# A change to a kernel

A Trainium2 kernel in Tile. Each change is traced through the code before it is run; then its result is given, and at the end why.

## The inputs

From the reference program:

~~~python
D_MODEL = 2048
BATCH = 1
SEQ = 512
DEPTH = 1
CHUNK = 64
LEFT_CHUNKS = 8
BAND = LEFT_CHUNKS + 1
MIX_WIDTH = D_MODEL
ATTN_WIDTH = MIX_WIDTH // 2
POOL_WIDTH = MIX_WIDTH - ATTN_WIDTH
HEAD_DIM = 128
N_HEADS = ATTN_WIDTH // HEAD_DIM
REL_CLIP = 128
POOL_WINDOWS = (2, 4, 8, 16)
N_POOL_GROUPS = len(POOL_WINDOWS)
POOL_GROUP = POOL_WIDTH // N_POOL_GROUPS
IN_WIDTH = 3 * ATTN_WIDTH + POOL_WIDTH
D_FF = 5632
CONV_WIDTH = 3
NORM_EPS = 1e-6
kernel_name = "hybrid_chunked_attn_multiscale_pool_convffn"
_drawn_inputs = setup_inputs
def setup_inputs(seed: int = 0) -> dict:
    key = jax.random.key(seed)
    ks = jax.random.split(key, 16)
    f32 = jnp.float32
    nrm = lambda k, shape, s: jax.random.normal(k, shape, f32) * s
    gain = lambda k, n: 1.0 + 0.02 * jax.random.normal(k, (DEPTH, n), f32)
    return {
        "x": nrm(ks[0], (BATCH, SEQ, D_MODEL), 1.0),
        "pre_mix_g": gain(ks[1], D_MODEL),
        "w_in": nrm(ks[2], (DEPTH, D_MODEL, IN_WIDTH), D_MODEL ** -0.5),
        "rel_bias": nrm(ks[3], (DEPTH, N_HEADS, 2 * REL_CLIP + 1), 0.1),
        "pool_w": nrm(ks[4], (DEPTH, N_POOL_GROUPS, POOL_GROUP, POOL_GROUP), POOL_GROUP ** -0.5),
        "pool_scale": gain(ks[5], POOL_WIDTH),
        "w_o": nrm(ks[6], (DEPTH, MIX_WIDTH, D_MODEL), MIX_WIDTH ** -0.5),
        "post_mix_g": gain(ks[7], D_MODEL),
        "pre_ffn_g": gain(ks[8], D_MODEL),
        "w_up": nrm(ks[9], (DEPTH, D_MODEL, 2 * D_FF), D_MODEL ** -0.5),
        "conv_w": nrm(ks[10], (DEPTH, CONV_WIDTH, 2 * D_FF), CONV_WIDTH ** -0.5),
        "conv_b": nrm(ks[11], (DEPTH, 2 * D_FF), 0.01),
        "w_down": nrm(ks[12], (DEPTH, D_FF, D_MODEL), D_FF ** -0.5),
        "post_ffn_g": gain(ks[13], D_MODEL),
    }
def setup_inputs(seed=0):
    import zlib
    import numpy as np
    out = dict(_drawn_inputs(seed))
    spreads = {}
    factors = {'pre_mix_g': 3.249,
     'rel_bias': 5.425,
     'pool_scale': 3.342,
     'post_mix_g': 3.428,
     'pre_ffn_g': 3.434,
     'conv_b': 6.831,
     'post_ffn_g': 4.813}
    for name, (base, spread) in spreads.items():
        noise = np.random.default_rng([zlib.crc32(name.encode()), seed]).standard_normal(out[name].shape)
        drawn = base * np.exp(spread * noise) if base else spread * noise
        out[name] = __import__('jax').numpy.asarray(drawn.astype(out[name].dtype))
    for name, factor in factors.items():
        out[name] = (out[name] * factor).astype(out[name].dtype)
    return out
~~~

## The kernel

This version passes the check below. Parts that the changes do not touch are left out, as marked.

~~~python
import math
from contextlib import ExitStack, nullcontext
import concourse.bass as bass
import concourse.tile as tile
from concourse import mybir
from concourse._compat import with_exitstack
from concourse.masks import make_identity
F32 = mybir.dt.float32
F32R = mybir.dt.float32r
AF = mybir.ActivationFunctionType
ALU = mybir.AluOpType
AX = mybir.AxisListType
P = 128
S = 512
D = 2048
NT = S // P
KD = D // P
CHUNK = 64
HEADS = 8
DH = 128
ATTN = HEADS * DH
WINDOWS = (2, 4, 8, 16)
F = 5632
KF = F // P
EPS = 1e-6
WARM = 9
NU = KF // 2
PLAIN = 3
CU = 4
AHEAD = 3
ADD4 = True
SCALE = 1.0 / math.sqrt(DH)
PAD = 16
WIDE = S + 64
V_PREMIX = 0
V_PREFFN = V_PREMIX + KD
V_PSCALE = V_PREFFN + KD
V_CONV = V_PSCALE + 8
V_ALL = V_CONV + 4 * 2 * KF
def f32(ap):
    return ap.bitcast(F32)
def rows(w, r0, c0, a, b):
    return w[r0:r0 + a * P, c0:c0 + b].rearrange("(a p) c -> p a c", p=P)
class Weights:
    def __init__(self, specs, load, ahead):
        self.specs, self.load, self.ahead, self.tiles, self.used = specs, load, ahead, [], 0
    def prefetch(self, n=None):
        upto = min(len(self.specs), self.used + (self.ahead if n is None else n))
        while len(self.tiles) < upto:
            self.tiles.append(self.load(*self.specs[len(self.tiles)]))
    def get(self, name, ahead=None):
        assert self.specs[self.used][0] == name, (self.specs[self.used][0], name)
        self.used += 1
        self.prefetch(0)
        self.prefetch(ahead)
        tile_, self.tiles[self.used - 1] = self.tiles[self.used - 1], None
        return tile_
@with_exitstack
def encoder_layer(ctx: ExitStack, tc: tile.TileContext, x, xT, vecs, rel, post_mix, post_ffn,
# ... lines 60 to 62 left out
    const = ctx.enter_context(tc.tile_pool(name="const", bufs=1))
    phase = ctx.enter_context(ExitStack())
    big = phase.enter_context(tc.tile_pool(name="big", bufs=1))
    mixing = ctx.enter_context(ExitStack())
    acc = mixing.enter_context(tc.tile_pool(name="acc", bufs=1))
    psum = ctx.enter_context(tc.tile_pool(name="psum", bufs=8, space=bass.MemoryType.PSUM))
    dram = ctx.enter_context(tc.tile_pool(name="dram", bufs=1, space=bass.MemoryType.DRAM))
    def place(pool, n):
        pool.tile([P, n // 4], F32, tag="place", bufs=1, name="place")
    place(const, 224)
    def bank(name):
        return psum.tile([P, 512], F32, tag="ps", name=name)
    def acc8(name, which, dt=F32):
        return acc.tile([P, 2048], dt, tag="acc" + which, bufs=2, name=name)
    def raw4(name):
        return big.tile([P, 1024], F32, tag="raw", bufs=5, name=name)
    def w4(name):
        return big.tile([P, 1024], F32R, tag="w4", bufs=8, name=name)
    vec = const.tile([P, V_ALL], F32, name="vec")
    nc.sync.dma_start(vec[:, :V_CONV], vecs[:, :V_CONV])
    ident = const.tile([P, P], F32, name="ident")
    make_identity(nc, ident)
    ones = const.tile([P, 1], F32, name="ones")
    nc.vector.memset(ones, 1.0)
    early = const.tile([P, P], F32, name="early")
    nc.vector.memset(early, 0.0)
    table = const.tile([P, 1], F32, name="table")
    nc.scalar.activation(table, ones, AF.Copy)
    mhalf = const.tile([P, NT], F32, name="mhalf")
    nc.vector.memset(mhalf, -0.5)
    idle = bank("idle")
    for _ in range(WARM):
        nc.tensor.matmul(idle[:, :P], early, early, start=True, stop=True)
    def col(v, i):
        return vec[:, v + i:v + i + 1]
    def split(hi, lo, src, scale=None):
        if scale is None:
            rounded = nc.scalar.activation(hi, src, AF.Copy)
            nc.vector.tensor_sub(lo, src, f32(hi))
        else:
            rounded = nc.scalar.activation(hi, src, AF.Copy, scale=scale)
            nc.vector.scalar_tensor_tensor(lo, src, scale, f32(hi), op0=ALU.mult, op1=ALU.subtract)
        split.last = rounded.ins
        return rounded.ins
    def load_w(name, src, a, b):
        n = a * b
        raw, hi, lo = raw4(name + "r"), w4(name + "h"), w4(name + "l")
        load_w.last = nc.sync.dma_start(raw[:, :n].rearrange("p (a b) -> p a b", a=a), src).ins
        split(hi[:, :n], lo[:, :n], raw[:, :n])
        return tuple(v[:, :n].rearrange("p (a b) -> p a b", a=a) for v in (hi, lo))
    def mm3(ps, l, r, first, last):
        nc.tensor.matmul(ps, l[0], r[0], start=first, stop=False)
        nc.tensor.matmul(ps, l[0], r[1], start=False, stop=False)
        nc.tensor.matmul(ps, l[1], r[0], start=False, stop=last)
    def mm2(ps, l, pair, first, last, onto):
        n = pair.shape[-1]
        nc.tensor.matmul(ps.rearrange("p (a b) -> p a b", a=2), l[0], pair, start=first, stop=False,
                         skip_group_check=onto)
        nc.tensor.matmul(ps[:, :n], l[1], pair[:, 0, :], start=False, stop=last, skip_group_check=onto)
    def new_pair(name, a, b):
        return big.tile([P, 2, a, b], F32R, tag="hT", bufs=4, name=name)
    def new_hT(name):
        return [new_pair(f"{name}{i}", 4, S) for i in range(4)]
    def blk(hT, kb, sl=slice(None)):
        return tuple(hT[kb // 4][:, part, kb % 4, sl] for part in range(2))
    def part(w, *idx):
        return tuple(v[(slice(None),) + idx] for v in w)
    def token_sums(ps, squares):
        for t in range(NT):
            nc.tensor.matmul(ps[:, t:t + 1], squares[:, t * P:(t + 1) * P], ones, start=True, stop=True)
    def rstd(r, ssq):
        nc.vector.tensor_scalar(r, ssq, 1.0 / D, EPS, op0=ALU.mult, op1=ALU.add)
        nc.gpsimd.tensor_tensor(r, r, mhalf[:, :r.shape[-1]], op=ALU.pow)
    def spread(ps, r):
        for t in range(NT):
            nc.tensor.transpose(ps[:, t * P:(t + 1) * P], r[:, t:t + 1].to_broadcast([P, P]), ident)
    def halves(name, w, c0, a, b):
        n = KD // a
        return [(f"{name}_{i}", rows(w, i * a * P, c0, a, b), a, b) for i in range(n)]
    def head_cols(what, h):
        return {"q": 0, "k": ATTN, "u": 3 * ATTN}[what] + h * P
    def qk_specs(h):
        return halves(f"q{h}", w_in, head_cols("q", h), 8, P), halves(f"k{h}", w_in, head_cols("k", h), 8, P)
    def v_specs(i):
        return halves(f"v{i}", w_in, 2 * ATTN + i * 512, 2, 512)
    def pm_spec(g):
        return [(f"pm{g}", pool_w[g].rearrange("(a p) c -> p a c", p=P), 2, 256)]
    WO = 1, 7, 2, 5, 6, 3, 4
    wo_sum = {i: [dram.tile([P, 8, 512], F32, name=f"wt{i}{cc}") for cc in range(2)] for i in (7, 5, 6, 4)}
    def wo_block(cc, j, l):
        cs = slice(l * D // 2 + cc * 512, l * D // 2 + (cc + 1) * 512)
        return w_o[j * 1024:(j + 1) * 1024, cs].rearrange("(k p) n -> p k n", p=P)
    def wo_specs(i, cc):
        whole = wo_sum[i][cc] if i in wo_sum else wo_block(cc, *{1: (0, 0), 2: (1, 0), 3: (1, 1)}[i])
        parts = [slice(2 * k, 2 * k + 2) for k in range(4)]
        return [(f"wo{i}_{cc}_{k}", whole[:, sl, :], 2, 512)
                for k, sl in enumerate(parts)]
    specs = v_specs(0)
    for h in range(1, HEADS):
# ... lines 162 to 180 left out
    first_sum = {i: [dram.tile([P, CU, S], F32, name=f"t{i}{cc}") for cc in range(2)] for i in (5, 7, 6, 4)}
    def first_block(cc, j, l):
        cs = slice(l * D // 2 + cc * S, l * D // 2 + (cc + 1) * S)
        return w_down[:2 * P * CU, cs].rearrange("(u j p) n -> p u j n", j=2, p=P)[:, :, j, :]
    def sums_in_dram():
        def copy(dest, source):
            with tc.issue_after(load_w.last):
                nc.sync.dma_start(dest, source)
        def add(dest, source):
            nc.gpsimd.dma_start(dest, source, accum_op=ALU.add)
        def wo_step(step, i, at):
            for cc in range(2):
                source = wo_block(cc, *at) if type(at) is tuple else wo_sum[at][cc]
                for k in range(2):
                    sl = slice(4 * k, 4 * k + 4)
                    step(wo_sum[i][cc][:, sl, :], source[:, sl, :])
                    yield
        for step, i, at in ((copy, 7, (1, 1)), (add, 7, (0, 1)), (copy, 5, (0, 0)), (add, 5, (0, 1)),
                            (copy, 6, 5), (add, 6, (1, 1)), (copy, 4, 6), (add, 4, (1, 0))):
            yield from wo_step(step, i, at)
        for step, i, at in ((copy, 5, (0, 0)), (add, 5, (0, 1)), (copy, 7, (1, 1)), (copy, 6, 5),
                            (add, 7, (0, 1)), (add, 6, (1, 1)), (copy, 4, 6), (add, 4, (1, 0))):
            for cc in range(2):
                step(first_sum[i][cc], first_block(cc, *at) if type(at) is tuple else first_sum[at][cc])
                yield
    sums_step = sums_in_dram()
    RR = const.tile([P, 2, S], F32, name="RR")
    R = RR[:, 0, :]
    rt = const.tile([P, NT], F32, name="rt")
    xt = [acc8(f"xT{i}", "AABB"[i]).rearrange("p (a b) -> p a b", a=4) for i in range(4)]
    hT = new_hT("hT")
    first = {}
    for s in [s for pair in zip(*qk_specs(0)) for s in pair]:
        first[s[0]] = raw4(s[0] + "r"), w4(s[0] + "h"), w4(s[0] + "l")
    ps0 = {what: bank(what + "0") for what in "qk"}
    chunks = {0: 1, 1: 3, 4: 4, 8: 4, 12: 4}
    for kb in range(KD):
        i, o = divmod(kb, 8)
        nc.sync.dma_start(xt[kb // 4][:, kb % 4, :], xT[kb * P:(kb + 1) * P, :])
        for what in "qk":
            if kb in chunks:
                raw, hi, lo = first[f"{what}0_{i}"]
                sl = slice(o * P, (o + chunks[kb]) * P)
                nc.sync.dma_start(raw[:, sl].rearrange("p (a b) -> p a b", b=P),
                                  rows(w_in, kb * P, head_cols(what, 0), chunks[kb], P))
                split(hi[:, sl], lo[:, sl], raw[:, sl])
        last_split = split(*blk(hT, kb), xt[kb // 4][:, kb % 4, :], col(V_PREMIX, kb))
        for what in "qk":
            _, hi, lo = first[f"{what}0_{i}"]
            sl = slice(o * P, (o + 1) * P)
            mm3(ps0[what], (hi[:, sl], lo[:, sl]), blk(hT, kb), kb == 0, kb == KD - 1)
# ... lines 232 to 234 left out
    def mix(kb):
        return mixT[kb // 4][:, kb % 4, :]
    with tc.tile_pool(name="p1", bufs=2, reuse_waits="tile") as p1:
        def t512(tag, dt=F32, bufs=2):
            return p1.tile([P, S], dt, tag=tag, bufs=bufs, name=tag)
# ... lines 240 to 249 left out
        recip = p1.tile([P, len(WINDOWS), PAD], F32, name="recip", bufs=1)
# ... lines 251 to 254 left out
        pth = p1.tile([P, 1408], F32R, tag="pth", bufs=1, name="pth")
        ptl = p1.tile([P, 1408], F32R, tag="ptl", bufs=1, name="ptl")
        PT_AT, PT_Q = (0, 512, 896, 1152), (0, P, 2 * P, 2 * P)
# ... lines 258 to 262 left out
        def keep(what, h, ps):
            f = t512("tmp")
            nc.vector.tensor_mul(f, ps, R)
            hi, lo = t512(what + "h", F32R), t512(what + "l", F32R)
            split(hi, lo, f)
            state[what, h] = hi, lo
        def project(name, between=None):
            ps = bank(name)
            for i in range(2):
                if i and between:
                    between()
                w = weights.get(f"{name}_{i}")
                for j in range(8):
                    kb = 8 * i + j
                    mm3(ps, part(w, j), blk(hT, kb), kb == 0, kb == KD - 1)
            return ps
        def head(what, h):
            keep(what, h, project(f"{what}{h}"))
        def v_group(i, between=None):
            ps = [bank(f"v{i}_{t}") for t in range(NT)]
            for c in range(8):
                w = weights.get(f"v{i}_{c}")
                for j in range(2):
                    kb = 2 * c + j
                    for t in range(NT):
                        mm3(ps[t], blk(hT, kb, slice(t * P, (t + 1) * P)), part(w, j), kb == 0, kb == KD - 1)
                if c == 3 and between:
                    between()
            return ps
        def v_keep(i, ps):
            vh, vl = (acc8(f"v{p}{i}", "B", F32R).rearrange("p (a b) -> p a b", a=NT) for p in "hl")
            for t in range(NT):
                split(vh[:, t, :], vl[:, t, :], ps[t], rt[:, t:t + 1])
            state["v"] = vh, vl
        def load_bias(h):
            state["bias", h] = t512("bias", bufs=1)
            nc.sync.dma_start(state["bias", h], rel[h])
        def scores(h):
# ... lines 301 to 307 left out
            for t in range(NT):
# ... lines 309 to 313 left out
                nm = p1.tile([P, 1], F32, tag="st", bufs=16, name="nm")
                nc.vector.tensor_reduce(nm, s[:, :n], axis=AX.X, op=ALU.max, negate=True)
                sm = p1.tile([P, 1], F32, tag="st", bufs=16, name="sm")
                nc.scalar.activation(s[:, :n], s[:, :n], AF.Exp, bias=nm, accum_out=sm)
                rs = p1.tile([P, 1], F32, tag="st", bufs=16, name="rs")
# ... lines 319 to 323 left out
        def turn(h):
            probs = [state.pop(("p", h, t)) for t in range(NT)]
            pts = [bank(f"pt{h}_{k}") for k in range(3)]
            pts = [pts[0], pts[1][:, P:], pts[2][:, 2 * P:], pts[1][:, :P]]
            for k in (0, 1, 3, 2):
                for t in range(k, NT):
                    nc.tensor.transpose(pts[k][:, (t - k) * P:(t - k + 1) * P],
                                        probs[t][:, k * P:(k + 1) * P], ident)
            for k in range(NT):
                n, at = S - k * P, PT_AT[k] + k * P - PT_Q[k]
                split(pth[:, at:at + n], ptl[:, at:at + n], pts[k])
        def values(h):
            ps = bank(f"a{h}")
            d = slice((h % 4) * DH, (h % 4 + 1) * DH)
            for k in range(NT):
                sl = slice(PT_AT[k], PT_AT[k] + S - PT_Q[k])
                mm3(ps[:, PT_Q[k]:], part(state["v"], k, d), (pth[:, sl], ptl[:, sl]), k == 0, k == NT - 1)
            nc.scalar.activation(mix(h), ps, AF.Copy)
        def pool_proj(g, j):
            pool_keep(g, j, project(f"u{2 * g + j}"))
        def pool_keep(g, j, ps):
            w = WINDOWS[g]
            u = p1.tile([P, WIDE], F32, tag="u", bufs=2, name="u")[:, :PAD + S]
# ... lines 347 to 349 left out
            while step < w:
                nxt = p1.tile([P, WIDE], F32, tag="us", bufs=2, name="us")[:, :PAD + S]
# ... lines 352 to 355 left out
            edge = p1.tile([P, PAD], F32, tag="uf", bufs=2, name="uf")
# ... lines 357 to 365 left out
        def pool_mix(g, keep_):
            w = weights.get(f"pm{g}")
            d = [state.pop(("pool", g, a)) for a in range(2)]
            for j in range(2):
                ps = bank(f"pm{g}_{j}")
                for a in range(2):
                    mm3(ps, part(w, a, slice(j * P, (j + 1) * P)), d[a], a == 0, a == 1)
                keep_(HEADS + 2 * g + j, ps, col(V_PSCALE, 2 * g + j))
        def keep_mix(kb, ps, scale):
            nc.scalar.activation(mix(kb), ps, AF.Copy, scale=scale)
# ... lines 376 to 379 left out
        def spread1():
            spread(psr, rt)
            nc.vector.tensor_copy(R, psr)
# ... lines 383 to 427 left out
        T = S // 2
        def half(k, t):
            return [mixT[2 * k + i][:, :, t * T:(t + 1) * T] for i in range(2)]
        def wo_left(name, k, t, tiles=None):
            if not tiles:
                pair = new_pair(name, 8, T)
                tiles = [pair[:, p] for p in range(2)]
            parts = tiles
            for i, v in enumerate(half(k, t)):
                split(*(w[:, 4 * i:4 * i + 4, :] for w in parts), v)
            return parts
        def wo_product(i, cc, left, between=None):
            ps = [bank(f"m{i}{cc}{t}") for t in range(2)]
            if cc:
                next(sums_step)
            for q in range(4):
                w = weights.get(f"wo{i}_{cc}_{q}")
                for j in range(2):
                    kb = 2 * q + j
                    for t in range(2):
                        mm3(ps[t], tuple(v[:, kb, t * P:(t + 1) * P] for v in left), part(w, j), kb == 0, kb == 7)
                if between:
                    between(q)
            return ps
# ... lines 452 to 459 left out
    x2d = [dram.tile([P, D], F32, name=f"x2d{t}") for t in range(2, NT)]
    with tc.tile_pool(name="p2", bufs=1, reuse_waits="tile") as p2:
        def rows2(name):
            return p2.tile([P, 2, D // 2], F32, tag=name, name=name)
        y16, y7 = rows2("y16"), rows2("y7")
        gain = p2.tile([P, D], F32, name="gain")
        nc.sync.dma_start(gain, post_mix[None, :].to_broadcast([P, D]))
        small = p2.tile([P, 64], F32, name="small")
# ... lines 468 to 471 left out
        def columns(cc):
            return slice(cc * 512, (cc + 1) * 512)
        def copy_out(y, cc, ps):
            for t in range(2):
                nc.scalar.activation(y[:, t, columns(cc)], ps[t], AF.Copy)
        def add_out(y, cc, ps, other=None):
            for t in range(2):
                nc.vector.tensor_add(y[:, t, columns(cc)], ps[t], (other or y)[:, t, columns(cc)])
        def square(v, total):
            junk = p2.tile([P, D // 2], F32, tag="junk", name="junk")
            nc.scalar.activation(junk[:, :v.shape[-1]], v, AF.Square, accum_out=total)
        def scaled(y, l, cs=slice(0, D // 2)):
            g = gain[:, l * D // 2 + cs.start:l * D // 2 + cs.stop]
            nc.vector.tensor_mul(y[:, :, cs], y[:, :, cs], g[:, None, :].to_broadcast([P, 2, cs.stop - cs.start]))
# ... lines 486 to 517 left out
        scaled(y22, 1)
        def finish(y, cc, ps, t0, l, at):
            add_out(y, cc, ps)
            for t in range(2):
                square(y[:, t, columns(cc)], ssq[:, t0 + t, at:at + 1])
            scaled(y, l, columns(cc))
        def norm(t0):
            r = rm[:, t0:t0 + 2, :]
            nc.vector.reduce_sum(r[:, :, 0], ssq[:, t0:t0 + 2, :], axis=AX.X)
            nc.vector.tensor_scalar(r[:, :, 0], r[:, :, 0], 1.0 / D, EPS, op0=ALU.mult, op1=ALU.add)
            nc.gpsimd.tensor_tensor(r[:, :, 0], r[:, :, 0], mhalf[:, :2], op=ALU.pow)
            nc.vector.tensor_scalar_mul(r[:, :, 1], r[:, :, 0], -1.0)
        xn = {}
        def load_x(t, tile_):
            xn[t] = tile_
            nc.sync.dma_start(xn[t], x[t * P:(t + 1) * P, :])
        def x2(t0, y, l, cs):
            for t in range(2):
                v = xn[t0 + t][:, l * D // 2 + cs.start:l * D // 2 + cs.stop]
                nc.vector.scalar_tensor_tensor(v, y[:, t, cs], rm[:, t0 + t, l:l + 1], v, op0=ALU.mult, op1=ALU.add)
        def keep_x(t0):
            for t in range(t0, t0 + 2):
                for l in range(2):
                    square(xn[t][:, l * D // 2:(l + 1) * D // 2], ssq2[:, t, l:l + 1])
                nc.sync.dma_start(x2d[t - 2] if t >= 2 else out[t * P:(t + 1) * P, :], xn[t])
        def turn_back(t0, pair):
            ps = bank(f"xt{t0}_{pair}")
            for k in range(2):
                kb = 2 * pair + k
                for t in range(2):
                    nc.tensor.transpose(ps[:, k * T + t * P:k * T + (t + 1) * P],
                                        xn[t0 + t][:, kb * P:(kb + 1) * P], ident)
            for k in range(2):
                kb = 2 * pair + k
                split(*blk(hT, kb, slice(t0 * P, t0 * P + T)), ps[:, k * T:(k + 1) * T], col(V_PREFFN, kb))
        whole = slice(0, D // 2)
        for cc in range(2):
            finish(y12, cc, wo_product(3, cc, s4), 0, 1, 1 + cc)
        norm(0)
        for t in range(2):
            load_x(t, acc8(f"x{t}", "B"))
        hT = new_hT("gT")
        ps4 = wo_product(4, 0, a22)
        x2(0, y11, 0, whole)
        x2(0, y12, 1, whole)
        finish(y21, 0, ps4, 2, 0, 1)
        def first_half(q):
            for i in range(2):
                turn_back(0, 2 * q + i)
        ps4 = wo_product(4, 1, a22, first_half)
        keep_x(0)
        for t in range(2):
            load_x(2 + t, p2.tile([P, D], F32, tag=("y11", "y12")[t], name=f"x{2 + t}"))
        finish(y21, 1, ps4, 2, 0, 2)
        norm(2)
        ups = [[bank(f"up0_{p}_{j}") for j in range(2)] for p in range(2)]
        gate_w = []
        def gate_part(q, t0):
            sl = slice(t0 * P, t0 * P + T)
            for kb in range(4 * q, 4 * q + 4):
                for j in range(2):
                    mm3(ups[0][j][:, sl], part(gate_w[q], j, slice(kb % 4 * P, (kb % 4 + 1) * P)), blk(hT, kb, sl),
                        kb == 0, kb == KD - 1)
        for q in range(4):
            gate_w.append(weights.get(f"w00_{q}", 3 - q))
            gate_part(q, 0)
        for q in range(5):
            if q < 4:
                x2(2, (y21, y22)[q // 2], q // 2, columns(q % 2))
                for i in range(2):
                    turn_back(2, 2 * q + i)
            if q:
                gate_part(q - 1, 2)
                weights.prefetch(q)
        keep_x(2)
        for q in range(4):
            w = weights.get(f"w10_{q}")
            for kb in range(4 * q, 4 * q + 4):
                for j in range(2):
                    mm3(ups[1][j], part(w, j, slice(kb % 4 * P, (kb % 4 + 1) * P)), blk(hT, kb),
                        kb == 0, kb == KD - 1)
        nc.vector.reduce_sum(total, ssq2, axis=AX.X)
        rstd(rt, total)
    mixing.close()
    NC = (NU - 2) // CU
    H, C = S // 2, D // 2
    gd = [[dram.tile([P, CU, 2, H], F32, name=f"gd{c}_{i}") for i in range(2)] for c in range(NC)]
    gd_last = [dram.tile([P, 2, S], F32, name=f"gd{u}") for u in (NU - 2, NU - 1)]
    sums = {n: dram.tile([2 * P, C], F32, name=f"sum{n}") for n in ("11", "16", "53", "74", "57")}
    place(ctx.enter_context(tc.tile_pool(name="place", bufs=1, side="right")), 224)
    summed = ctx.enter_context(ExitStack())
    sums_pool = summed.enter_context(tc.tile_pool(name="ps", bufs=1, side="right", reuse_waits="tile"))
    pr = None
    later, turns = {}, {}
    def right_tile(tag, name, dt=F32R):
        n = turns[tag] = turns.get(tag, -1) + 1
        if later and n % (2 + LATER[tag]) >= 2:
            return later[tag](name, dt)
        return pr.tile([P, CU, S], dt, tag=tag, bufs=2, name=name)
    LATER = {"raw1": 1, "wh": 2, "wl": 1}
    def raw1(name, dt=F32):
        return right_tile("raw1", name, dt)
    def right(c, cc):
        def load(j, l):
            b = later["raw2"](f"b{j}{l}") if j else raw1(f"b{j}{l}")
            r, cs = 256 * CU * c, slice(l * C + cc * S, l * C + (cc + 1) * S)
            nc.sync.dma_start(b, w_down[r:r + 256 * CU, cs].rearrange(
                "(u j p) n -> p u j n", j=2, p=P)[:, :, j, :])
            return b
        b = {}
        order = yield
        while True:
            i = order
            if c == 0:
                v = first_right(cc, i, raw1 if ORDER0.index((cc, i)) % 5 < 3 else later["raw2"])
            else:
                for jl in {1: (11, 12), 7: (22,), 2: (21,)}.get(i, ()):
                    b[jl] = load(jl // 10 - 1, jl % 10 - 1)
# ... lines 636 to 644 left out
            hi, lo = right_tile("wh", "bh"), right_tile("wl", "bl")
            split(hi, lo, v)
            order = yield hi, lo
    def first_right(cc, i, ring):
        v = ring(f"t{i}")
        source = first_sum[i][cc] if i in first_sum else first_block(cc, *{1: (0, 0), 2: (1, 0), 3: (1, 1)}[i])
        with tc.issue_after(first_right.last) if first_right.last else nullcontext():
            first_right.last = nc.sync.dma_start(v, source).ins
        return v
    first_right.last = None
    ORDER = 1, 5, 7, 6, 2, 3, 4
    LAST = 1, 2, 5, 7, 6, 3, 4
    ORDER0 = ((0, 1), (1, 1), (0, 2), (1, 2), *((cc, i) for i in (5, 6, 3, 7, 4) for cc in range(2)))
    DEST = {1: "16", 5: "57", 7: "57", 6: "16", 2: "11", 3: "53", 4: "74"}
    ADDED = {2: 1, 3: 5, 4: 7}
    kept, begun = {}, set()
    def multiply(l, r):
        ps = [bank(f"p{t}") for t in range(2)]
        for u in range(CU):
            for t in range(2):
                mm3(ps[t], part(l, u, slice(t * P, (t + 1) * P)), part(r, u), u == 0, u == CU - 1)
        return ps
    def keep_product(c, cc, i, ps):
        if i in ADDED:
            v = before = kept.pop((cc, ADDED[i]))
            if (c, i) == (0, 2):
                v = later["part"]("part")
            for t in range(2):
                nc.vector.tensor_add(v[:, t, :], ps[t], before[:, t, :])
        else:
            v = later["part"]("part")
            for t in range(2):
                nc.scalar.activation(v[:, t, :], ps[t], AF.Copy)
            kept[cc, i] = v
        n = DEST[i]
        dest = sums[n][:, cc * S:(cc + 1) * S].rearrange("(t p) n -> p t n", p=P)
        if (n, cc) in begun:
            nc.gpsimd.dma_start(dest, v, accum_op=ALU.add)
        else:
            nc.gpsimd.dma_start(dest, v)
            begun.add((n, cc))
    with tc.tile_pool(name="p3", bufs=2, reuse_waits="tile") as p3:
        def taps(z, b, c):
            v = [col(V_CONV, 4 * b + i) for i in range(4)]
            nc.scalar.activation(c, z, AF.Identity, scale=v[2], bias=v[3])
            nc.vector.scalar_tensor_tensor(c[:, 1:], z[:, :S - 1], v[1], c[:, 1:], op0=ALU.mult, op1=ALU.add)
            nc.vector.scalar_tensor_tensor(c[:, 2:], z[:, :S - 2], v[0], c[:, 2:], op0=ALU.mult, op1=ALU.add)
        def new_z():
            return p3.tile([P, 2, S], F32, tag="z", bufs=1, name="z")
        def flat(v):
            return v.rearrange("p a b -> p (a b)")
        def gate(u, z):
            a = p3.tile([P, 2, S], F32, tag="ca", bufs=1, name="ca")
            for j in range(2):
                taps(z[:, j, :], 2 * u + j, a[:, j, :])
            nc.scalar.activation(flat(a), flat(a), AF.Gelu_apprx_tanh)
            return a
        def product(u, g, z):
            for j in range(2):
                c = p3.tile([P, S], F32, tag="cb", bufs=1, name="cb")
                taps(z[:, j, :], KF + 2 * u + j, c)
                nc.vector.tensor_mul(g[:, j, :], g[:, j, :], c)
            if u < NC * CU:
                for i in range(2):
                    nc.gpsimd.dma_start(gd[u // CU][i][:, u % CU, :, :], g[:, :, i * H:(i + 1) * H])
            else:
                nc.gpsimd.dma_start(gd_last[u - NC * CU], g)
        def normed(ps):
            z = new_z()
            for j in range(2):
                nc.vector.tensor_mul(z[:, j, :], ps[j], R)
            return z
        def up(u, p, between=()):
            ps = [bank(f"up{u}_{p}_{j}") for j in range(2)]
            between = list(between)
            for i in range(4):
                w = weights.get(f"w{p}{u}_{i}")
                factors.prefetch(4 - len(weights.specs) + weights.used)
                for kb in range(4 * i, 4 * i + 4):
                    for j in range(2):
                        mm3(ps[j], part(w, j, slice(kb % 4 * P, (kb % 4 + 1) * P)), blk(hT, kb),
                            kb == 0, kb == KD - 1)
                step = between.pop(0) if between else None
                if step:
                    step()
                next(sums_step, None)
            return ps
        def spread2():
            psr = bank("R2")
            spread(psr, rt)
            nc.vector.tensor_copy(R, psr)
            nc.vector.tensor_scalar_mul(RR[:, 1, :], R, -1.0)
        T = S // 2
        hs = {i: sums_pool.tile([P, 2, 8, T], F32R, tag=f"h{i}", bufs=1, name=f"h{i}") for i in (5, 3, 6)}
        def quarter(k, t, i):
            return tuple(hT[2 * k + i][:, p, :, t * T:(t + 1) * T] for p in range(2))
        def h_factor(i, kb):
            if i in hs:
                return hs[i][:, :, kb, :]
            k, t = {1: (0, 0), 7: (0, 1), 2: (1, 0), 4: (1, 1)}[i]
            return hT[2 * k + kb // 4][:, :, kb % 4, t * T:(t + 1) * T]
        def raw_x(name):
            return p3.tile([P, 1024], F32, tag="x", bufs=4, name=name)
        differences = []
        def h_sums(i):
            def whole(k, t):
                v = raw_x(f"q{k}{t}").rearrange("p (a b) -> p a b", a=4)
                hi, lo = quarter(k, t, i)
                nc.vector.tensor_add(v, f32(hi), f32(lo))
                return v
            def keep(n, v):
                hi, lo = (hs[n][:, p, 4 * i:4 * i + 4, :] for p in range(2))
                split(hi, lo, v)
            a22, a21 = whole(1, 1), whole(0, 1)
            nc.vector.tensor_sub(a22, a22, a21)
            keep(5, a22)
            a11 = whole(0, 0)
            nc.vector.tensor_sub(a21, a11, a21)
            differences.append(a21)
            nc.vector.scalar_tensor_tensor(a11, a22, -1.0, a11, op0=ALU.mult, op1=ALU.subtract)
            keep(6, a11)
# ... lines 766 to 768 left out
        def h_difference():
            for i, v in enumerate(differences):
                split(*quarter(0, 1, i), v)
        class Factors:
            RAW, AHEAD = 10, 4
            def __init__(self):
                n = 2 * (NU - PLAIN)
                self.alone = 0, n - 1
                place_of = {1: 0, 6: 8, 2: 2, 7: 10, 5: 4, 4: 12, 3: 6}
                order = sorted((7 * k + at, k, i) for k in range(n) for i, at in place_of.items())
                end = [(n - 1, 1), (n - 2, 6), (n - 1, 5), (n - 2, 7), (n - 1, 3), (n - 1, 6), (n - 2, 4),
                       (n - 1, 7), (n - 1, 2), (n - 1, 4)]
                self.order = [(k, i) for _, k, i in order if (k, i) not in end] + end
                self.raw, self.made, self.loaded, self.used = {}, [], 0, 0
            def block(self, k, m, kh):
                return w_up[PLAIN + k // 2, k % 2, m, kh]
            def load(self, k, i):
                def raw(what, tile_, m, kh):
                    nc.sync.dma_start(tile_, self.block(k, m, kh))
                    self.raw[k, what] = tile_
                if i == 1:
                    raw("w" if k in self.alone else "x", raw_x("wx"), 0, 0)
                elif i == 5 and k in self.alone:
                    raw("x", raw_x("wx"), 0, 0)
                    self.add(k, "x", 1, 0)
                elif i == 3:
# ... lines 795 to 797 left out
            def add(self, k, what, m, kh):
                nc.gpsimd.dma_start(self.raw[k, what], self.block(k, m, kh), accum_op=ALU.add)
            def make(self, k, i):
                what = {1: "w" if k in self.alone else "x", 3: "y", 7: "y", 2: "z"}.get(i, "x")
                v = self.raw[k, what]
                if i == 4 and not ADD4:
                    nc.vector.tensor_add(v, v, self.raw[k, "z"])
                hi, lo = w4("wfh"), w4("wfl")
                split(hi, lo, v)
                if i == 1 and k not in self.alone:
                    self.add(k, "x", 1, 0)
                elif i == 5:
                    self.add(k, "x", 1, 1)
                elif i == 6 and ADD4:
                    self.add(k, "x", 0, 1)
                elif i == 3:
                    self.add(k, "y", 1, 0)
                self.made.append(tuple(v.rearrange("p (a b) -> p a b", a=8) for v in (hi, lo)))
            def prefetch(self, n):
                while self.loaded < min(len(self.order), self.used + n + self.RAW - self.AHEAD) and n > 0:
                    self.load(*self.order[self.loaded])
                    self.loaded += 1
                while len(self.made) < min(len(self.order), self.used + n):
                    self.make(*self.order[len(self.made)])
            def get(self, n=AHEAD):
                self.used += 1
                self.prefetch(0)
                self.prefetch(n)
                v, self.made[self.used - 1] = self.made[self.used - 1], None
                return v
        factors = Factors()
        banks, gates = {}, {}
        BANK = {1: "a", 6: "a", 7: "a", 4: "a", 5: "g", 3: "g", 2: "d"}
        FIRST = 1, 5, 2
        zs = {}
        def pair_tile(tag, n, bufs=1):
            return p3.tile([P, n, 2, T], F32, tag=tag, bufs=bufs, name=tag)
        def wide(v):
            return v.rearrange("p a b c -> p (a b c)")
        def keep(k, i):
            if i == 1:
                zs[k, "1"] = pair_tile("za", 1, 2)
                nc.scalar.activation(wide(zs[k, "1"]), banks[k, "a"], AF.Copy)
            elif i == 2:
                v = wide(zs[k, "1"])
                nc.vector.tensor_add(v, banks.pop((k, "d")), v)
            elif i == 5:
                zs[k, "5"] = pair_tile("zb", 1)
                nc.scalar.activation(wide(zs[k, "5"]), banks[k, "g"], AF.Copy)
            elif i == 6:
                zs[k, "m"] = pair_tile("zm", 2)
                v = wide(zs[k, "m"][:, :1])
                nc.scalar.activation(v, banks[k, "a"], AF.Copy)
                nc.vector.tensor_add(v, banks.pop((k, "g")), v)
            elif i == 7:
                v = wide(zs[k, "m"][:, 1:])
                nc.scalar.activation(v, banks[k, "a"], AF.Copy)
                nc.vector.tensor_add(v, wide(zs.pop((k, "5"))), v)
            elif i == 4:
                keep_all(k)
        def keep_all(k):
            one, m, a = zs.pop((k, "1")), zs.pop((k, "m")), banks.pop((k, "a"))
            z = new_z()
            nc.vector.tensor_add(z[:, 0, :T], one[:, 0, 0], one[:, 0, 1])
            nc.vector.tensor_add(z[:, 1].rearrange("p (a b) -> p a b", a=2), m[:, :, 0], m[:, :, 1])
            nc.scalar.activation(z[:, 0, T:], a[:, T:], AF.Copy)
            nc.vector.tensor_add(z[:, 0, T:], a[:, :T], z[:, 0, T:])
            nc.vector.tensor_mul(flat(z), flat(z), flat(RR))
            u = PLAIN + k // 2
            if k % 2:
                product(u, gates.pop(u), z)
            else:
                gates[u] = gate(u, z)
        def seven(k, i):
            w = factors.get()
            if i in FIRST:
                banks[k, BANK[i]] = bank(f"q{BANK[i]}_{k}")
            ps = banks[k, BANK[i]]
            for kb in range(8):
                mm2(ps, part(w, kb), h_factor(i, kb), i in FIRST and kb == 0, kb == 7, i not in FIRST)
        def first_left():
            v = raw4("a").rearrange("p (u n) -> p u n", u=CU)
            nc.sync.dma_start(v, gd[0][0][:, :, 0, :])
            hi, lo = (w4(f"a{p}").rearrange("p (u n) -> p u n", u=CU) for p in "hl")
            split(hi, lo, v)
            return hi, lo
        z = up(1, 0, [spread2, lambda: product(0, gate(0, normed(ups[0])), normed(ups[1]))])
        a = gate(1, normed(z))
        z = up(1, 1, [lambda: h_sums(0)])
# ... lines 887 to 893 left out
        for r in rights:
            next(r)
        end = factors.alone[-1]
        def next_first():
            cc, i = ORDER0[len(firsts)]
            r = rights[cc].send(i)
            firsts.append((firsts[0][0] if firsts else first_left(), r))
        for k, i in factors.order:
            seven(k, i)
            keep(k, i)
            if (k, i) == (end, 6):
                summed.close()
                pr = ctx.enter_context(tc.tile_pool(name="pr", bufs=2, side="right", reuse_waits="tile"))
            if (k, i) in ((end, 6), (end, 7)):
                next_first()
        firsts = [multiply(l, r) for l, r in firsts]
    phase.close()
    with tc.tile_pool(name="p4", bufs=2, reuse_waits="tile") as p4:
        def ring(tag, shape, n):
            return lambda name, dt=F32: p4.tile([P, *shape], dt, tag=tag, bufs=n, name=name)
        raw2 = later["raw2"] = ring("raw2", (CU, S), 2)
        half_g = ring("g", (CU, 2, H), 2)
        slot_h, slot_l = ring("ah", (CU, H), 8), ring("al", (CU, H), 8)
        scratch = ring("scratch", (CU, H), 1)
        product_part = later["part"] = ring("part", (2, S), 5)
        for tag, n in LATER.items():
            later[tag] = ring(tag, (CU, S), n)
        for r in (later["raw1"], later["wh"], half_g, product_part, raw2, later["wl"], slot_h, slot_l, scratch):
            r("place")
        def left(c):
            def load(i):
                g = half_g(f"gc{i}")
                nc.sync.dma_start(g, gd[c][i])
                return [g[:, :, j, :] for j in range(2)]
# ... lines 928 to 930 left out
            while True:
                if 7 not in v and (c or i not in (1, 2)):
                    a21, a22 = load(1)
                    s = scratch("s")
                    v.update({5: s, 7: a21, 6: s, 4: a22})
                if i in (5, 7) and state is None:
                    nc.vector.tensor_sub(s, a22, a21)
                    state = "n1"
                if i == 5 and state == "s2" or i == 6:
                    nc.vector.scalar_tensor_tensor(s, s, -1.0, a11, op0=ALU.mult, op1=ALU.subtract)
                    state = "n1" if i == 5 else "s2"
                if i == 7:
                    nc.vector.tensor_sub(a21, a11, a21)
                if i == 3:
                    nc.vector.scalar_tensor_tensor(a12, a12, -1.0, s, op0=ALU.mult, op1=ALU.subtract)
                hi, lo = slot_h("ah", F32R), slot_l("al", F32R)
                split(hi, lo, v[i])
                i = yield hi, lo
        def factors():
            nonlocal right_split
            for c in range(NC):
# ... lines 952 to 954 left out
                if c:
                    rs = [right(c, cc) for cc in range(2)]
                    for r in rs:
                        next(r)
                order = [(cc, i) for cc, o in ((0, ORDER), (1, LAST if c == NC - 1 else ORDER)) for i in o]
                for cc, i in order if c else ORDER0[2:]:
                    r = rs[cc].send(i)
                    right_split = split.last
                    if i not in made:
                        made[i] = ls.send(i)
                    yield c, cc, i, made[i], r
        ready, right_split = [], None
        def next_product():
            c, cc, i, l, r = ready.pop(0)
            keep_product(c, cc, i, multiply(l, r))
        for f in factors():
            ready.append(f)
            if firsts:
                with tc.issue_after(right_split), tc.issue_after(split.last):
                    for cc, ps in enumerate(firsts):
                        keep_product(0, cc, 1, ps)
                firsts = ()
            if len(ready) > AHEAD:
                next_product()
        def last_g(i):
            v, hi, lo = scratch("gr"), slot_h("gh", F32R), slot_l("gl", F32R)
            v, hi, lo = (t.rearrange("p a b -> p (a b)").rearrange("p (j n) -> p j n", j=2) for t in (v, hi, lo))
            nc.sync.dma_start(v, gd_last[i])
            split(hi, lo, v)
            return hi, lo
        def last_w(i, cb, both):
            v = (slot_h, slot_l)[i]("wr").rearrange("p a b -> p (a b)").rearrange("p (j n) -> p j n", j=2)
            nc.sync.dma_start(v, rows(w_down, 256 * (NU - 2 + i), 512 * cb, 2, 512))
            hi, lo = both[:, :2, :], both[:, 2:, :]
            split(hi, lo, v)
            return hi, lo
        gs, ws = [last_g(0), last_g(1)], {}
# ... lines 992 to 997 left out
        def row(ring_, name):
            return ring_(name).rearrange("p a b -> p (a b)")
# ... lines 1000 to 1002 left out
        def load_sum(n, t, dest=None):
            if dest is None:
                dest = row((slot_h, slot_l)[t], f"sum{n}{t}")
            nc.sync.dma_start(dest, sums[n][t * P:(t + 1) * P, :])
            return dest
        y = [ring_(f"y{t}").rearrange("p a b -> p (a b)") if t < 2 else
             ring_(f"y{t}").rearrange("p a b c -> p (a b c)") for t, ring_ in enumerate((raw2, raw2, half_g, half_g))]
        def last_block(ps, i, t, cols):
            cb = cols.start // 512
            cs = slice(cols.start - cb * 512, cols.stop - cb * 512)
            for j in range(2):
                mm3(ps, part(gs[i], j, slice(t * P, (t + 1) * P)), part(ws[i, cb], j, cs),
                    i == j == 0, i == j == 1)
        def blocks(t):
            sizes = [512] * 3 + ([256] * 2 if t == NT - 1 else [512])
            ends = [sum(sizes[:i + 1]) for i in range(len(sizes))]
            return [slice(e - n, e) for e, n in zip(ends, sizes)]
        def piece(tag, bufs, n=S):
            return p4.tile([P, n], F32, tag=tag, bufs=bufs, name=tag)
        parts, scaled, ssqs, befores = [[] for _ in range(NT)], [[] for _ in range(NT)], {}, {}
        def last(t, cols):
            ps = bank(f"yl{t}")[:, :cols.stop - cols.start]
            for i in range(2):
# ... lines 1026 to 1088 left out
def kernel(x, pre_mix_g, w_in, rel_bias, pool_w, pool_scale, w_o, post_mix_g,
# ... lines 1090 to 1097 left out
    def cols(v):
        return v.reshape(-1, P).T
# ... lines 1100 to 1113 left out
    for name, a in ins.items():
        a = np.ascontiguousarray(a)
        arrays[f"in_{name}"] = a
        aps.append(nc.dram_tensor(f"in_{name}", a.shape, mybir.dt.from_np(a.dtype), kind="ExternalInput").ap())
    out = nc.dram_tensor("out_0", (S, D), F32, kind="ExternalOutput").ap()
# ... lines 1119 to 1123 left out
~~~

## The check

Each version is built for the chip and then run in the instruction-level simulator with its race detector on. The run must end, and the outputs must be finite and agree with the reference within bounds. A version can fail by a data race, a semaphore race, a deadlock, NaN or inf, wrong values, a read of memory that it has not written, or a refusal by the build. The simulator fills memory that was never written with NaN and refuses most reads of bytes that still belong to an earlier tile. Tile gives a tile its slot at its first write; tiles of one tag take their slots in the order in which the code first writes them, while other ready work may be reordered; a deadlock over slots is found when the kernel is built.

## Change 1, to the kernel above

~~~diff
--- before.py
+++ after.py
@@ -112,19 +112,28 @@
         return tuple(v[:, :n].rearrange("p (a b) -> p a b", a=a) for v in (hi, lo))
     def mm3(ps, l, r, first, last):
         nc.tensor.matmul(ps, l[0], r[0], start=first, stop=False)
-        nc.tensor.matmul(ps, l[0], r[1], start=False, stop=False)
+        low = ps if len(r[1].shape) == 2 else ps.rearrange("p (a b) -> p a b", a=2)
+        nc.tensor.matmul(low, l[0], r[1], start=False, stop=False)
         nc.tensor.matmul(ps, l[1], r[0], start=False, stop=last)
-    def mm2(ps, l, pair, first, last, onto):
-        n = pair.shape[-1]
-        nc.tensor.matmul(ps.rearrange("p (a b) -> p a b", a=2), l[0], pair, start=first, stop=False,
-                         skip_group_check=onto)
-        nc.tensor.matmul(ps[:, :n], l[1], pair[:, 0, :], start=False, stop=last, skip_group_check=onto)
+    def mm2(ps, l, pair, hi, first, last, onto):
+        n = pair.shape[-1] // 2
+        sl = slice(hi * n, (hi + 1) * n)
+        nc.tensor.matmul(ps, l[0], pair, start=first, stop=False, skip_group_check=onto)
+        nc.tensor.matmul(ps[:, sl], l[1], pair[:, sl], start=False, stop=last, skip_group_check=onto)
     def new_pair(name, a, b):
         return big.tile([P, 2, a, b], F32R, tag="hT", bufs=4, name=name)
     def new_hT(name):
         return [new_pair(f"{name}{i}", 4, S) for i in range(4)]
     def blk(hT, kb, sl=slice(None)):
         return tuple(hT[kb // 4][:, part, kb % 4, sl] for part in range(2))
+    AT = (1, 0), (2, 3)
+    def new_gT():
+        return [big.tile([P, 4, 4, S // 2], F32R, tag="hT", bufs=4, name=f"gT{i}") for i in range(4)]
+    def g_half(gT, kb, t):
+        return tuple(gT[kb // 4][:, kb % 4, at, :] for at in AT[t])
+    def g_both(gT, kb):
+        v = gT[kb // 4][:, kb % 4]
+        return v[:, 1:3, :].rearrange("p a b -> p (a b)"), v[:, 0:4:3, :]
     def part(w, *idx):
         return tuple(v[(slice(None),) + idx] for v in w)
     def token_sums(ps, squares):
@@ -549,14 +558,14 @@
                                         xn[t0 + t][:, kb * P:(kb + 1) * P], ident)
             for k in range(2):
                 kb = 2 * pair + k
-                split(*blk(hT, kb, slice(t0 * P, t0 * P + T)), ps[:, k * T:(k + 1) * T], col(V_PREFFN, kb))
+                split(*g_half(hT, kb, t0 // 2), ps[:, k * T:(k + 1) * T], col(V_PREFFN, kb))
         whole = slice(0, D // 2)
         for cc in range(2):
             finish(y12, cc, wo_product(3, cc, s4), 0, 1, 1 + cc)
         norm(0)
         for t in range(2):
             load_x(t, acc8(f"x{t}", "B"))
-        hT = new_hT("gT")
+        hT = new_gT()
         ps4 = wo_product(4, 0, a22)
         x2(0, y11, 0, whole)
         x2(0, y12, 1, whole)
@@ -576,7 +585,7 @@
             sl = slice(t0 * P, t0 * P + T)
             for kb in range(4 * q, 4 * q + 4):
                 for j in range(2):
-                    mm3(ups[0][j][:, sl], part(gate_w[q], j, slice(kb % 4 * P, (kb % 4 + 1) * P)), blk(hT, kb, sl),
+                    mm3(ups[0][j][:, sl], part(gate_w[q], j, slice(kb % 4 * P, (kb % 4 + 1) * P)), g_half(hT, kb, t0 // 2),
                         kb == 0, kb == KD - 1)
         for q in range(4):
             gate_w.append(weights.get(f"w00_{q}", 3 - q))
@@ -594,7 +603,7 @@
             w = weights.get(f"w10_{q}")
             for kb in range(4 * q, 4 * q + 4):
                 for j in range(2):
-                    mm3(ups[1][j], part(w, j, slice(kb % 4 * P, (kb % 4 + 1) * P)), blk(hT, kb),
+                    mm3(ups[1][j], part(w, j, slice(kb % 4 * P, (kb % 4 + 1) * P)), g_both(hT, kb),
                         kb == 0, kb == KD - 1)
         nc.vector.reduce_sum(total, ssq2, axis=AX.X)
         rstd(rt, total)
@@ -722,7 +731,7 @@
                 factors.prefetch(4 - len(weights.specs) + weights.used)
                 for kb in range(4 * i, 4 * i + 4):
                     for j in range(2):
-                        mm3(ps[j], part(w, j, slice(kb % 4 * P, (kb % 4 + 1) * P)), blk(hT, kb),
+                        mm3(ps[j], part(w, j, slice(kb % 4 * P, (kb % 4 + 1) * P)), g_both(hT, kb),
                             kb == 0, kb == KD - 1)
                 step = between.pop(0) if between else None
                 if step:
@@ -735,14 +744,14 @@
             nc.vector.tensor_copy(R, psr)
             nc.vector.tensor_scalar_mul(RR[:, 1, :], R, -1.0)
         T = S // 2
-        hs = {i: sums_pool.tile([P, 2, 8, T], F32R, tag=f"h{i}", bufs=1, name=f"h{i}") for i in (5, 3, 6)}
+        hs = {i: sums_pool.tile([P, 8, 2, T], F32R, tag=f"h{i}", bufs=1, name=f"h{i}") for i in (5, 3, 6)}
         def quarter(k, t, i):
-            return tuple(hT[2 * k + i][:, p, :, t * T:(t + 1) * T] for p in range(2))
+            return tuple(hT[2 * k + i][:, :, at, :] for at in AT[t])
         def h_factor(i, kb):
             if i in hs:
-                return hs[i][:, :, kb, :]
+                return hs[i][:, kb].rearrange("p a b -> p (a b)"), 0
             k, t = {1: (0, 0), 7: (0, 1), 2: (1, 0), 4: (1, 1)}[i]
-            return hT[2 * k + kb // 4][:, :, kb % 4, t * T:(t + 1) * T]
+            return hT[2 * k + kb // 4][:, kb % 4, 2 * t:2 * t + 2].rearrange("p a b -> p (a b)"), 1 - t
         def raw_x(name):
             return p3.tile([P, 1024], F32, tag="x", bufs=4, name=name)
         differences = []
@@ -753,7 +762,7 @@
                 nc.vector.tensor_add(v, f32(hi), f32(lo))
                 return v
             def keep(n, v):
-                hi, lo = (hs[n][:, p, 4 * i:4 * i + 4, :] for p in range(2))
+                hi, lo = (hs[n][:, 4 * i:4 * i + 4, p, :] for p in range(2))
                 split(hi, lo, v)
             a22, a21 = whole(1, 1), whole(0, 1)
             nc.vector.tensor_sub(a22, a22, a21)
@@ -775,10 +784,11 @@
                 n = 2 * (NU - PLAIN)
                 self.alone = 0, n - 1
                 place_of = {1: 0, 6: 8, 2: 2, 7: 10, 5: 4, 4: 12, 3: 6}
+                begin = [(0, 1), (0, 5), (0, 2), (0, 3)]
+                end = [(n - 1, 5), (n - 2, 6), (n - 1, 3), (n - 1, 1), (n - 2, 7), (n - 1, 6), (n - 2, 4),
+                       (n - 1, 7), (n - 1, 2), (n - 1, 4)]
                 order = sorted((7 * k + at, k, i) for k in range(n) for i, at in place_of.items())
-                end = [(n - 1, 1), (n - 2, 6), (n - 1, 5), (n - 2, 7), (n - 1, 3), (n - 1, 6), (n - 2, 4),
-                       (n - 1, 7), (n - 1, 2), (n - 1, 4)]
-                self.order = [(k, i) for _, k, i in order if (k, i) not in end] + end
+                self.order = begin + [(k, i) for _, k, i in order if (k, i) not in begin + end] + end
                 self.raw, self.made, self.loaded, self.used = {}, [], 0, 0
             def block(self, k, m, kh):
                 return w_up[PLAIN + k // 2, k % 2, m, kh]
@@ -842,8 +852,8 @@
                 v = wide(zs[k, "1"])
                 nc.vector.tensor_add(v, banks.pop((k, "d")), v)
             elif i == 5:
-                zs[k, "5"] = pair_tile("zb", 1)
-                nc.scalar.activation(wide(zs[k, "5"]), banks[k, "g"], AF.Copy)
+                zs[k, "5"] = raw_x("zb")[:, :S] if k == end else wide(pair_tile("zb", 1))
+                nc.scalar.activation(zs[k, "5"], banks[k, "g"], AF.Copy)
             elif i == 6:
                 zs[k, "m"] = pair_tile("zm", 2)
                 v = wide(zs[k, "m"][:, :1])
@@ -852,7 +862,7 @@
             elif i == 7:
                 v = wide(zs[k, "m"][:, 1:])
                 nc.scalar.activation(v, banks[k, "a"], AF.Copy)
-                nc.vector.tensor_add(v, wide(zs.pop((k, "5"))), v)
+                nc.vector.tensor_add(v, zs.pop((k, "5")), v)
             elif i == 4:
                 keep_all(k)
         def keep_all(k):
@@ -874,7 +884,7 @@
                 banks[k, BANK[i]] = bank(f"q{BANK[i]}_{k}")
             ps = banks[k, BANK[i]]
             for kb in range(8):
-                mm2(ps, part(w, kb), h_factor(i, kb), i in FIRST and kb == 0, kb == 7, i not in FIRST)
+                mm2(ps, part(w, kb), *h_factor(i, kb), i in FIRST and kb == 0, kb == 7, i not in FIRST)
         def first_left():
             v = raw4("a").rearrange("p (u n) -> p u n", u=CU)
             nc.sync.dma_start(v, gd[0][0][:, :, 0, :])
@@ -904,7 +914,7 @@
             if (k, i) == (end, 6):
                 summed.close()
                 pr = ctx.enter_context(tc.tile_pool(name="pr", bufs=2, side="right", reuse_waits="tile"))
-            if (k, i) in ((end, 6), (end, 7)):
+            if (k, i) in ((end, 6), (end - 1, 4)):
                 next_first()
         firsts = [multiply(l, r) for l, r in firsts]
     phase.close()
~~~

### Trace

1. The hunks in the order of the diff:
   - `mm3`: the middle product writes `low`, which is `ps` or its `[P,2,256]` view.
   - `mm2`: takes a flat 512-wide pair and the index `hi` of its high half.
   - New `AT`, `new_gT` (tag "hT", `[P,4,4,256]`), `g_half` and `g_both`.
   - `turn_back`, `gate_part`, the `w10` loop and `up` read or write through them.
   - `hs` becomes `[P,8,2,T]`; `quarter`, `h_factor` and `keep(n, v)` follow.
   - `Factors` gets a `begin` list and a reordered `end`.
   - `keep(k, 5)` puts the last copy in `raw_x("zb")` (tag "x") instead of "zb".
   - `seven` unpacks `*h_factor`; the second `next_first` moves to `(end - 1, 4)`.

2. Size and writers of gT. The old tile is 2·4·512 = 4096 words, 16 KiB. The new one is 4·4·256 = 4096 words. Tag, bufs and bytes are equal. `turn_back` writes slots `AT[0] = (1, 0)` for t0=0: high in slot 1, low in slot 0. For t0=2, `t0 // 2` = 1 gives high in slot 2, low in slot 3. Each of the 16 kb has all four slots written once both turns have run, kb=15 being tile 3, row 3.

3. Readers of gT in the up products. `gate_part(q, 0)` reads slots 1 and 0 after `first_half`; `gate_part(q, 2)` reads 2 and 3 after `turn_back(2, ...)`. `g_both` takes `v[:, 1:3, :]`, which is high t0, high t1, contiguous and 512 wide, and `v[:, 0:4:3, :]`, slots 0 and 3, low t0, low t1. The token order agrees between the two, and with `R`.

4. Do shapes agree in `mm3`? `r[1]` is `[P,2,256]` for `g_both`, so `low` is `[P,2,256]` with a=2, 512 columns in one bank. The first matmul with start=True covers all 512 columns, so the middle one adds everywhere. The other printed callers pass `part(w, j)`, `blk`, `g_half`, `ptl[:, sl]` or `part(r, u)`, each two-dimensional, and keep the old form. Dim 0 stays the partition in both views, as the Trainium skill's SBUF page requires. Closed.

5. Does `h_factor` name the high half correctly? For t=0, slots 0:2 are (low, high) and 1−t = 1. For t=1, slots 2:4 are (high, low) and 1−t = 0. For `hs`, `keep` writes p=0 high and p=1 low, and the index is 0. In `mm2` n = 256, and `ps[:, sl]` receives `l[1]` times `pair[:, sl]`, the high half. All three are right.

6. Bank "a" now mixes orders: factor 1 puts low·w in columns 0:256, factors 6, 7 and 4 may put it elsewhere. Does a reader depend on a half? `keep_all` adds `one[:, 0, 0]` and `one[:, 0, 1]`, adds `m[:, :, 0]` and `m[:, :, 1]`, and adds `a[:, T:]` to `a[:, :T]`. The snapshots are added elementwise, and every one is folded at the end. The fold is linear, so the position of a half does not matter. Closed by those lines.

7. Accumulation bits. The Trainium skill's PSUM page says a first matmul clears the bits of the whole bank. Here that matmul, at `kb == 0` of a FIRST factor, writes all 512 columns; the later half write adds. Factors 6, 7, 4 and 3 go onto complete banks. No open group shares a bank with another, as a, g and d are separate tiles.

8. `quarter` gives `[P,4,256]` for high and low, the same shape as `whole`'s `a=4` view. `h_difference` overwrites slots 2 and 3 of tiles 0 and 1. Its call lies in the omitted lines (the part after `up(1, 1, ...)`), but it covers the same data as before. Part of `h_sums` is omitted and is not guessed at.

9. Factor order at the start: (0,1), (0,5), (0,2), (0,3), then (1,1), (0,6), (1,2). The first `prefetch(1)` loads 0+1+10−4 = 7 entries, so the load for i==3 comes before any make. Wherever "y" and "z" are loaded within it, (0,2) comes later. `raw` "x" goes 5, then 6, then 4 for k=0, matching its adds (1,1) and (0,1). The sequence of loads w0, x0, x1 is unchanged.

10. Order at the end: (n−1,5), (n−2,6), (n−1,3), (n−1,1), (n−2,7), (n−1,6), (n−2,4), (n−1,7), (n−1,2), (n−1,4). For n−1, x goes 5, 6, 4; y goes 3, 7; bank g is 5, 3 and is popped at 6; bank a is 1, 6, 7, 4; `zs[k, "1"]` exists before 2. The filter excludes `begin + end`, so no entry is lost or doubled.

11. Does the ring "x" with 4 slots deadlock on "zb"? At `keep(end, 5)` everything is already loaded, as used+10 passes the 9 remaining entries. Printed users then are x(n−2), x(n−1), w(n−1), and "zb" as the fourth. x(n−3) is last used by (n−3,4) at 7(n−3)+12 = 7n−9, ahead of the end list. `w` frees at the make of (n−1,1). "zb" can therefore get a slot without waiting on its own consumers. The load lines for i==3 are omitted; that they do not use tag "x" is likely, not shown.

12. Is the old tag "zb" safe? zb(n−2) lives until (n−2,7); the last copy no longer touches it. That removes a wait in which (n−1,3), now before (n−2,7), would have needed the copy. `end` is assigned before the loop calls `keep`. `raw_x("zb")[:, :S]` is 512 wide, like the bank.

13. Tag "zm" has bufs=1: (n−1,6) writes while zm(n−2) lives until (n−2,4). The matmuls of (n−2,4) need only bank a of n−2 and their factor, and `keep_all(n-2)` reads that bank, so the old tile frees without the new one. "za" has two slots for n−2 and n−1. PSUM holds at most a(n−2), g(n−2), g(n−1), a(n−1), then d(n−1), under 8.

14. `summed.close()` follows (end,6). The later factors are 4, 7, 2, 4; none is in `hs` (5, 3, 6), so no closed tile is read. `(end - 1, 4)` is the very next entry and occurs once, after `pr` exists. It is still the second call, ORDER0[1] = (1,1), and the two-slot tags hold both. The "w4" tiles of `first_left` come after all factors are made, and the slots free as the factors are used.

15. Forecast. No fault found. The riskiest access is the flat pair in bank "a" with mixed halves, closed by the folding adds in `keep_all`; next is "zb" in ring "x", closed by the count in step 11. Remaining doubt lies in the omitted load lines and in group checks on a half-bank stop. The version is expected to pass.

Verdict before the run: it passes the check (chance of passing: 86 in 100).

### Result

The version passed the check. It also gave the right result on a Trainium2 chip.

## Why change 1 passed

A near version deadlocked:

~~~text
DeadlockException: Deadlock detected!
Tile zb_12312 (needed by I-12313, InstActivation from kernel.py::856) is waiting for a slot of tag 'zb' (without tag= or offset=, a tile's tag is its name) of pool 'p3' (bufs=1); all of that tag's slots are held by zb_12229.
Tile wfh_12338 (needed by I-12340, InstActivation from kernel.py::100) is waiting for a slot of tag 'w4' of pool 'big' (bufs=8); all of that tag's slots are held by wfh_12233, wfh_12271, wfh_12291, wfh_12314, wfl_12234, wfl_12272, wfl_12292, wfl_12315.
If the tiles on a line above must be live at the same time, raise bufs= for their tag or give some of them another tag.
  line 1129, in kernel: with tile.TileContext(nc) as tc:
~~~

From that version to this one:

~~~diff
--- before.py
+++ after.py
@@ -853,6 +853,6 @@
                 nc.vector.tensor_add(v, banks.pop((k, "d")), v)
             elif i == 5:
-                zs[k, "5"] = pair_tile("zb", 1)
-                nc.scalar.activation(wide(zs[k, "5"]), banks[k, "g"], AF.Copy)
+                zs[k, "5"] = raw_x("zb")[:, :S] if k == end else wide(pair_tile("zb", 1))
+                nc.scalar.activation(zs[k, "5"], banks[k, "g"], AF.Copy)
             elif i == 6:
                 zs[k, "m"] = pair_tile("zm", 2)
@@ -863,5 +863,5 @@
                 v = wide(zs[k, "m"][:, 1:])
                 nc.scalar.activation(v, banks[k, "a"], AF.Copy)
-                nc.vector.tensor_add(v, wide(zs.pop((k, "5"))), v)
+                nc.vector.tensor_add(v, zs.pop((k, "5")), v)
             elif i == 4:
                 keep_all(k)
~~~

The riskiest place is the end order: `(n - 1, 5)` comes two entries before `(n - 1, 3)`, as it did before the change, but `(n - 2, 7)`, which stood between them, now comes after both. Factors 5 and 3 share bank "g", so the matmuls of `(n - 1, 3)` must wait until `keep(n - 1, 5)` has copied it.

In the near version that copy went to tag 'zb', bufs=1. The message shows `zb_12312` waiting for `zb_12229`, which is freed by the add in `keep(n - 2, 7)`. Counting `make` calls with AHEAD 4, the held w4 pairs are the factors (n-1,3), (n-1,1), (n-2,7) and (n-1,6), and `wfh_12338` is (n-2,4). The message does not say what stops (n-2,7); likely its matmuls stand behind the blocked (n-1,3).

`raw_x("zb")[:, :S] if k == end` breaks the cycle. Tag "x" has four slots, and the printed users then are x(n-2), x(n-1) and w(n-1). The earlier order had (n-2,7) before (n-1,3), so one "zb" slot sufficed. The rule comes from the message and the code: a one-slot tile must not be needed by work that has to run before the old tile's last reader can. The near version gives no program, so nothing reaches a chip.

The trace in hindsight. Step 12 decided it: it names the wait in which (n-1,3), now ahead of (n-2,7), needs the copy. Step 11 supplies the free slot; recounted, `used` is N-9 at `keep(end, 5)`, the load bound is N+1, and x, x, w plus "zb" make four. Step 13 also holds: (n-2,4) precedes (n-1,7), so "zm" does not repeat the pattern.

No step's conclusion proved false here. Step 4's list of the printed callers of `mm3` is incomplete: `pool_mix` passes `d[a]`, whose shape is set in left-out lines.

Step 11's remark on the i==3 loads is a guess about left-out lines; steps 8 and 9 also touch left-out calls and loads. The pass settles that these lines caused no build deadlock and that the half-bank `stop` was accepted. The chip result separately confirms the values there.

To carry over. When a work order is interleaved anew, check for each bufs=1 copy out of a PSUM bank that the old tile's last reader comes before the next matmul group that must wait for the new copy.
